# A change to a kernel

A Trainium2 kernel in Tile. Each change is traced through the code before it is run; then its result is given, and at the end why.

## The inputs

From the reference program:

~~~python
D_MODEL = 2048
BATCH = 1
SEQ = 256
DEPTH = 1
HEAD_DIM = 128
N_HEADS_TOTAL = D_MODEL // HEAD_DIM
N_HEADS_MOBA = N_HEADS_TOTAL // 2
N_HEADS_SB = N_HEADS_TOTAL - N_HEADS_MOBA
W_MOBA = N_HEADS_MOBA * HEAD_DIM
W_SB = N_HEADS_SB * HEAD_DIM
D_MIX = W_MOBA + W_SB
D_FF = -(-8 * D_MODEL // (3 * 256)) * 256
MOBA_BLOCK = 256
MOBA_TOPK = 3
MOBA_Q_CHUNK = 32
SB_Q_BLOCK = 128
ROPE_THETA = 500000.0
ROT_DIM = HEAD_DIM // 4
RMS_EPS = 1e-6
FFN_RES_SCALE = 0.5
kernel_name = "hybrid_moba_stickbreaking_macaron_block"
_drawn_inputs = setup_inputs
def setup_inputs(seed: int = 0) -> dict:
    key = jax.random.key(seed)
    ks = jax.random.split(key, 20)
    def w(k, shape, fan_in):
        return jax.random.normal(k, shape, jnp.float32) * (fan_in ** -0.5)
    def gain(k, n):
        return 1.0 + 0.02 * jax.random.normal(k, (DEPTH, n), jnp.float32)
    return {
        "x": jax.random.normal(ks[0], (BATCH, SEQ, D_MODEL), jnp.float32),
        "ffn1_pre_g": gain(ks[1], D_MODEL),
        "ffn1_w_gate": w(ks[2], (DEPTH, D_MODEL, D_FF), D_MODEL),
        "ffn1_w_up": w(ks[3], (DEPTH, D_MODEL, D_FF), D_MODEL),
        "ffn1_w_down": w(ks[4], (DEPTH, D_FF, D_MODEL), D_FF),
        "ffn1_post_g": gain(ks[5], D_MODEL),
        "mix_pre_g": gain(ks[6], D_MODEL),
        "w_in": w(ks[7], (DEPTH, D_MODEL, 3 * D_MIX), D_MODEL),
        "moba_out_g": gain(ks[8], W_MOBA),
        "sb_out_g": gain(ks[9], W_SB),
        "w_out": w(ks[10], (DEPTH, D_MIX, D_MODEL), D_MIX),
        "mix_post_g": gain(ks[11], D_MODEL),
        "ffn2_pre_g": gain(ks[12], D_MODEL),
        "ffn2_w_gate": w(ks[13], (DEPTH, D_MODEL, D_FF), D_MODEL),
        "ffn2_w_up": w(ks[14], (DEPTH, D_MODEL, D_FF), D_MODEL),
        "ffn2_w_down": w(ks[15], (DEPTH, D_FF, D_MODEL), D_FF),
        "ffn2_post_g": gain(ks[16], D_MODEL),
    }
def setup_inputs(seed=0):
    import zlib
    import numpy as np
    out = dict(_drawn_inputs(seed))
    spreads = {}
    factors = {'ffn1_pre_g': 3.313,
     'ffn1_post_g': 4.795,
     'mix_pre_g': 2.767,
     'moba_out_g': 24.58,
     'sb_out_g': 23.548,
     'mix_post_g': 11.931,
     'ffn2_pre_g': 20.59,
     'ffn2_post_g': 36.637}
    for name, (base, spread) in spreads.items():
        noise = np.random.default_rng([zlib.crc32(name.encode()), seed]).standard_normal(out[name].shape)
        drawn = base * np.exp(spread * noise) if base else spread * noise
        out[name] = __import__('jax').numpy.asarray(drawn.astype(out[name].dtype))
    for name, factor in factors.items():
        out[name] = (out[name] * factor).astype(out[name].dtype)
    return out
~~~

## The kernel

This version passes the check below. Parts that the changes do not touch are left out, as marked.

~~~python
from collections import deque
from contextlib import ExitStack
import numpy as np
import concourse.bass as bass
import concourse.tile as tile
from concourse import mybir
from concourse._compat import with_exitstack
F32 = mybir.dt.float32
F32R = mybir.dt.float32r
I32 = mybir.dt.int32
AF = mybir.ActivationFunctionType
ALU = mybir.AluOpType
AX = mybir.AxisListType
P = 128
T = 256
NT = T // P
D = 2048
KD = D // P
FF = 5632
KF = FF // P
HD = 128
NH = 8
CH = 512
NC = D // CH
ROT = 32
# ... lines 26 to 30 left out
G_MIXPRE, G_F2PRE, G_MOBA, G_SB, G_END = 0, 16, 32, 40, 48
M_TRI, M_NEGD, M_NEGS, M_COS, M_SIN, M_END = 0, 128, 512, 896, 1152, 1408
def constants():
# ... lines 34 to 37 left out
    above = np.where(i[None, :] > i[:, None], np.float32(NEG), np.float32(0))
    upto = np.where(i[None, :] <= i[:, None], np.float32(NEG), np.float32(0))
    for b in (0, 2 * P):
        m[:, M_NEGD + b:M_NEGD + b + P] = above
        m[:, M_NEGS + b:M_NEGS + b + P] = upto
    freq = np.float32(THETA) ** (-np.arange(0, ROT, 2, dtype=np.float32) / np.float32(ROT))
    ang = (np.arange(T, dtype=np.float32)[:, None] * freq.astype(np.float32)[None, :]).T
    cos, sin = np.cos(ang), np.sin(ang)
    m[:ROT, M_COS:M_COS + T] = np.concatenate([cos, cos])
    m[:ROT, M_SIN:M_SIN + T] = np.concatenate([-sin, sin])
    return c, m
class Weights:
    RAW, PARTS, WIDTH = 3, 4, 1024
    def __init__(self, nc, pool):
# ... lines 52 to 72 stand in the diff
            q = quarters(raw)
            eng.tensor_sub(q[:, 0], q[:, 0], q[:, 1])
            eng.tensor_sub(q[:, 1], q[:, 3], q[:, 1])
        def second(raw):
            q = quarters(raw)
            eng.tensor_add(q[:, 3], q[:, 3], q[:, 0])
            eng.tensor_sub(q[:, 2], q[:, 2], q[:, 3])
        return [
            self.piece(b, 2, CH, lambda raw: quarters(raw)[:, 0::3], first),
            self.piece(b, 1, CH, lambda raw: quarters(raw)[:, 2:3], second),
            self.piece(b, 2, CH, lambda raw: quarters(raw)[:, :2], None),
            self.piece(b, 2, CH, lambda raw: quarters(raw)[:, 2:], None),
# ... lines 85 to 94 stand in the diff
        n = self.split
        b, nk, cols, of, then = self.pieces[n]
        self.load_to(b)
        raw = of(self.raw[b])
        hi = self.pool.tile([P, nk, cols], F32R, tag="whi", name=f"whi{n}", bufs=self.PARTS)
        lo = self.pool.tile([P, nk, cols], F32R, tag="wlo", name=f"wlo{n}", bufs=self.PARTS)
        self.nc.scalar.copy(hi, raw)
        self.parts[n] = (hi, lo, nk)
        self.split += 1
        def low(eng, k0=0, k1=nk):
            eng.tensor_sub(lo[:, k0:k1], raw[:, k0:k1], hi[:, k0:k1].bitcast(F32))
            if then:
                then(self.raw[b])
        return low, lambda eng: low(eng, 0, nk // 2), lambda eng: low(eng, nk // 2, nk)
# ... lines 109 to 111 left out
    def get(self, i, ahead=PARTS - 1):
        self.split_to(i + ahead)
        self.load_to(self.pieces[i][0] + self.RAW - 1)
        return self.parts.pop(i)
class Slots:
    def __init__(self, pool, n):
        self.pool, self.free, self.of = pool, deque(range(n)), {}
    def take(self, shape, dtype, name):
        i = self.free.popleft()
        t = self.pool.tile(shape, dtype, tag=f"s{i}", name=name)
        self.of[name] = i
        return t
    def give(self, *names):
        for n in names:
            self.free.append(self.of.pop(n))
# ... lines 127 to 144 stand in the diff
        if todo:
            run_all(todo.popleft())
    def later(n, *steps):
        while len(todo) <= n:
            todo.append([])
        todo[n].extend(steps)
    def run_all(steps):
        for f in steps:
            f()
# ... lines 154 to 160 stand in the diff
                for c in range(4):
                    for j, w in ((0, wg), (1, wu)):
                        step = 2 if (n, c, j) == (1, 0, 0) else 4
                        plan["gu", n, fp] += [
                            (j, 4 * c + s * step, i) for s, i in enumerate(W.add(w, 4 * c, 4, c0, 2 * P, step))
                        ]
            else:
                plan["gu", n, fp] = [
# ... lines 169 to 186 stand in the diff
        out = []
        for c0, cols in ((0, 2 * CH), (2 * CH, CH), (3 * CH, CH)):
            nk = 2048 // cols
            out.append([])
            for k in range(0, len(ks), nk):
                ids = W.add(w, ks[k], nk, c0, cols)
                out[-1] += [(k + m * nk // 2, i) for m, i in enumerate(ids)]
        return out
    def plan_v(g):
        for half in range(2):
            c0 = (g * 3 * NH + 2 * NH) * P + half * 512
            plan["v", g, half] = [
                (4 * b + 2 * s, i) for b in range(4) for s, i in enumerate(W.add(a["w_in"], 4 * b, 4, c0, 512))
            ]
    def plan_qk(g):
        for hp in range(NH // 2):
            for j in range(2):
                c0 = (g * 3 * NH + j * NH + 2 * hp) * P
# ... lines 205 to 217 left out
    ident = const.tile([P, P], F32, name="ident")
    graw1 = tmp.tile([KD, P], F32, tag="acc", name="graw1")
    graw = tmp.tile([G_END, P], F32, tag="acc", name="graw")
    xn = const.tile([P, NT, D], F32, name="xn")
    xv = a["x"].rearrange("(t p) d -> p t d", p=P)
# ... lines 223 to 227 left out
    W.load_to(0)
    load_x(0, 1)
    W.load_to(1)
    load_x(1, 0)
    load_x(1, 1)
    W.load_to(2)
    for c in (2, 3):
        for t in range(NT):
            load_x(c, t)
    for off, name in ((G_MIXPRE, "mix_pre_g"), (G_F2PRE, "ffn2_pre_g"), (G_MOBA, "moba_out_g"), (G_SB, "sb_out_g")):
        g = a[name].rearrange("o (k p) -> (o k) p", p=P)
        nc.gpsimd.dma_start(graw[off:off + g.shape[0], :], g)
    G1 = const.tile([P, KD], F32, name="G1")
# ... lines 241 to 256 stand in the diff
    def weave(xs, ys):
        for m in range(max(len(xs), len(ys))):
            run_all(xs[m:m + 1])
            run_all(ys[m:m + 1])
    def rsqrt(v, s):
        h, u, y = (s[:, j:j + 1] for j in range(3))
        more = [
            lambda: nc.vector.tensor_scalar(u, y, y, h, op0=ALU.mult, op1=ALU.mult),
            lambda: nc.vector.scalar_tensor_tensor(y, u, 1.5, y, op0=ALU.add, op1=ALU.mult),
        ]
        return y, [
            lambda: nc.vector.tensor_scalar(y.bitcast(I32), v.bitcast(I32), -0.5, RSQRT0, op0=ALU.mult, op1=ALU.add),
            lambda: nc.vector.tensor_scalar_mul(h, v, -0.5),
        ] + more * 3
    class RowSq:
        def __init__(self, name, half=False):
            self.name, self.m = name, 4.0 if half else 1.0
            self.ss = tmp.tile([P, NT, NC], F32, tag="ssq", name=f"ssq_{name}")
        def add(self, t, c, src):
            d = tmp.tile([P, CH], F32, tag="sq", name="sqd", bufs=1)
            nc.scalar.activation(d, src, AF.Square, accum_out=self.ss[:, t, c:c + 1])
        def rstd(self, t):
            s = tmp.tile([P, 6], F32, tag="st", name=f"rs_{self.name}{t}", bufs=6)
            tot, base, v = (s[:, j:j + 1] for j in (3, 4, 5))
            y, steps = rsqrt(v, s)
            return y, [
                lambda: nc.vector.reduce_sum(tot, self.ss[:, t, :NC - 1], axis=AX.X),
                lambda: nc.vector.tensor_scalar(base, tot, self.m / D, self.m * EPS, op0=ALU.mult, op1=ALU.add),
            ], [
                lambda: nc.vector.tensor_scalar(v, self.ss[:, t, NC - 1:], self.m / D, base, op0=ALU.mult, op1=ALU.add),
            ] + steps
    class FeatSq:
        def __init__(self, name):
            self.name, self.n = name, 0
            self.acc = tmp.tile([P, T], F32, tag="acc", name=f"acc_{name}")
        def add(self, src):
            if self.n == 0:
                nc.scalar.activation(self.acc, src, AF.Square)
            else:
                sq = tmp.tile([P, T], F32, tag="right", name="sqf")
                nc.scalar.activation(sq, src, AF.Square)
                nc.gpsimd.tensor_add(self.acc, self.acc, sq)
            self.n += 1
        def rstd(self, n):
# ... lines 301 to 304 left out
            steps = []
            for t in range(NT):
                s = tmp.tile([P, 6], F32, tag="st", name=f"rs_{self.name}{t}", bufs=6)
                nc.vector.tensor_scalar(s[:, 4:5], ps[:, t:t + 1], 1.0 / n, EPS, op0=ALU.mult, op1=ALU.add)
                y, more = rsqrt(s[:, 4:5], s)
# ... lines 310 to 320 left out
    def split_rows(dst, src, gain):
        return (
            lambda: nc.scalar.activation(dst[:, 0, :], src, AF.Copy, scale=gain),
            lambda: nc.vector.scalar_tensor_tensor(
                dst[:, 1, :], src, gain, dst[:, 0, :].bitcast(F32), op0=ALU.mult, op1=ALU.subtract),
        )
    class Pre:
        def __init__(self, gains, name, post=None):
            self.names = [f"xg_{name}{m}" for m in range(KD // 2)]
            self.xg = [slots.take([P, 2, 2, T], F32R, x) for x in self.names]
            self.gains, self.name, self.post = gains, name, post
            self.sq = RowSq(f"pre_{name}")
            self.ready = set()
# ... lines 334 to 339 left out
        def turn(self, c, ts=(0, 1), n=2):
# ... lines 341 to 344 left out
            for b in range(4 // n):
# ... lines 346 to 350 left out
                for j, k in enumerate(ks):
                    dst = self.x(k)[:, :, slice(ts[0] * P, (ts[-1] + 1) * P)]
# ... lines 353 to 370 left out
    def mm_feat(ps, k0, part, xs, only=None):
        hi, lo, nk = part
# ... lines 373 to 388 left out
    def mm_tok(ps, part, j, x, t, first, last, terms=(0, 1, 2)):
        hi, lo, _ = part
        xh, xl = (x[:, s, t * P:(t + 1) * P] for s in range(2))
# ... lines 392 to 396 left out
    def product(name, pieces, x_of, done, cs, end=None):
        ps = [[bank(f"{name}_{t}{c}") for c in cs] for t in range(NT)]
        def mm(t, piece, part):
            k0 = piece[0]
            last = piece is pieces[-1]
            for j in range(part[2]):
                mm_tok(ps[t], part, j, x_of(k0 + j), t, k0 + j == 0, last and j == part[2] - 1)
# ... lines 404 to 418 left out
    def take_over(pre, mm, ids, need):
        after, los = pre.pending
# ... lines 421 to 430 left out
        else:
            _, low0, low1 = W.split_next()
# ... lines 433 to 452 left out
        _, low0, low1 = W.split_next()
# ... lines 454 to 468 left out
        ps = bank("warm")
        for _ in range(n):
# ... lines 471 to 490 left out
    def handover(post, make):
        def end(done, mm):
# ... lines 493 to 496 left out
            before, after = post.column(0)
# ... lines 498 to 500 left out
            _, low0, low1 = W.split_next()
# ... lines 502 to 505 left out
            before, after = post.column(1)
            run_all(before)
            pre.update(1, 0)
            mm(1, 1)
            W.split_next()[0](nc.gpsimd)
            mm(1, 2)
            done[1]()
            his, los = pre.turn(0, (0,))
            run_all(his)
            pre.pending = after, [lambda: None] * 2 + los
        return end
    def join(ps, tag):
        t = tmp.tile([P, T], F32, tag="right", name="right")
        nc.scalar.copy(t, ps[:, T:])
        s = tmp.tile([P, T], F32, tag=tag, name=tag)
# ... lines 521 to 530 stand in the diff
            return before, after
        def update(self, c, t, eng=None):
            x, f = xn[:, t, c * CH:(c + 1) * CH], self.fg[c][:, t]
            if eng is None:
                nc.vector.scalar_tensor_tensor(x, f, self.z[t], x, op0=ALU.mult, op1=ALU.add)
# ... lines 536 to 551 stand in the diff
    def ffn(n, pre, row_name, end_of):
# ... lines 553 to 584 stand in the diff
                nc.vector.tensor_mul(s, s, pre.R)
                nc.scalar.activation(s, s, AF.Silu)
                g.append(s)
            return run
        def up(ps, g, ft):
            def run():
                u = join(ps, "u")
                nc.vector.tensor_mul(u, u, pre.R)
                put_h(ft // 2, ft % 2, u, g[0])
            return run
        def first_pair(banks, ids):
            mm = lambda m, part, t=None: mm_feat(banks(ids[m][0]), ids[m][1], part, xs, t)
            if pre.post:
                first = 3
                take_over(pre, mm, [i for _, _, i in ids], 4)
            else:
                first = 2
                start(pre, mm, ids)
            sq = list(range(NC))
            for m in range(first, len(ids)):
                j, k0, i = ids[m]
                hi, lo, nk = W.get(i, 0)
                W.split_to(i + 1)
                if j == 1 and k0 + nk < KD:
                    mm(m, (hi, lo, 1))
                    pre.group((k0 + nk) // 4)
                    mm_feat(banks(j), k0 + 1, (hi[:, 1:], lo[:, 1:], nk - 1), xs)
                else:
                    pre.squares(sq.pop(0))
                    mm(m, (hi, lo, nk))
            for c in sq:
                pre.squares(c)
# ... lines 617 to 638 stand in the diff
                        for f in range(2):
                            later(f, gate(ps[0][f], gs[f]))
                    step()
            for f in range(2):
                if last:
                    later(f, up(ps[1][f], gs[f], 2 * fp + f))
# ... lines 645 to 725 stand in the diff
                                self.plain(x[:, j], part, j, t, (0,))
# ... lines 727 to 748 stand in the diff
    def next_pre(key, *args):
        def make():
            mix[key] = Pre(*args)
            return mix[key]
        return make
    def end_f1(post):
# ... lines 755 to 766 stand in the diff
        if (g, h // 2) not in qks:
            qks[g, h // 2] = slots.take([P, 2, 2, T], F32, f"qk{g}{h // 2}")
        return qks[g, h // 2][:, h % 2]
    def om(k):
        if k // 2 not in oms:
            oms[k // 2] = slots.take([P, 2, 2, T], F32R, f"om{k // 2}")
        return oms[k // 2][:, k % 2]
    cum = [slots.take([P, 7 * P], F32R, f"cum{m}") for m in range(2)]
    sps = [x[:, :6 * P].rearrange("p (m c) -> p m c", m=2) for x in cum]
    triR, onesR = (x[:, 6 * P:] for x in cum)
    nc.scalar.copy(onesR, ones)
    soft = const.tile([P, 3 * P], F32, name="soft")
    at = []
    swap = [(i + ROT // 2) % ROT for i in range(ROT)]
    def project_v(g, half):
        pv = {}
        def mm(m, part, ts):
            for t in ts:
                if t not in pv:
                    pv[t] = bank(f"pv{g}{half}{t}")
                for terms in ((0, 1), (2,)):
                    for j in range(part[2]):
                        k = ids[m][0] + j
                        mm_tok([pv[t]], part, j, pre.x(k), t, k == 0, k == KD - 1, terms)
        ids = plan["v", g, half]
        rest = 0
        if (g, half) == (1, 0):
            rest = 3
            take_over(pre, lambda m, part, t: mm(m, part, (t,)), [i for _, i in ids], 2)
        for m in range(rest, len(ids)):
            part = W.get(ids[m][1])
            mm(m, part, (0,))
            if rest and m in (3, 5):
                pre.group((m + 1) // 2)
            mm(m, part, (1,))
            step()
        if rest:
            for c in range(NC):
# ... lines 805 to 811 stand in the diff
        vts[g, half] = slots.take([P, NT, 512], F32, f"vt{g}{half}")
        for t in range(NT):
            nc.scalar.activation(vts[g, half][:, t], pv[t], AF.Copy, scale=pre.z[t])
    def put_qk(ps, g, j, h):
        def run():
            s = join(ps, "g")
            q = qk(g, h)[:, j, :]
            nc.vector.tensor_mul(q, s, pre.R)
            if g == 0:
                sh = tmp.tile([ROT, T], F32, tag="right", name="sh")
                nc.vector.stream_shuffle(sh, q[:ROT], swap)
                nc.gpsimd.tensor_mul(sh, sh, sinv)
                nc.gpsimd.tensor_mul(q[:ROT], q[:ROT], cosv)
                nc.gpsimd.tensor_add(q[:ROT], q[:ROT], sh)
        return run
    def out_head(g, h, p, ss):
        def run():
            po = bank(f"po{g}{h}")
            v = vts[g, h // 4][:, :, (h % 4) * HD:(h % 4 + 1) * HD]
            nc.tensor.matmul(po[:, :T], v[:, 0, :], p[:, :T], start=True, stop=False)
            nc.tensor.matmul(po[:, P:T], v[:, 1, :], p[:, T:], start=False, stop=True)
            nc.scalar.copy(qk(g, h)[:, 0, :], po[:, :T])
            ss.add(po[:, :T])
# ... lines 835 to 866 left out
    def stick(h, ss):
        q, k = (qk(1, h)[:, j, :] for j in range(2))
        z, e = weights_of(1, h), soft
        def logs():
# ... lines 871 to 878 left out
            hi, lo = (sps[h % 2][:, m] for m in range(2))
# ... lines 880 to 890 left out
    sums = [FeatSq("a"), FeatSq("b")]
    def norm(g, start):
        z, R = [], []
        def scale(h):
            def run():
                k = g * NH + h
                t = tmp.tile([P, T], F32, tag="u", name="on")
                hi, lo = om(k)[:, 0], om(k)[:, 1]
                c = G_MOBA + k
                nc.vector.scalar_tensor_tensor(t, qk(g, h)[:, 0, :], G[:, c:c + 1], R[0], op0=ALU.mult, op1=ALU.mult)
                nc.scalar.copy(hi, t)
                nc.vector.tensor_sub(lo, t, hi.bitcast(F32))
# ... lines 903 to 907 left out
    def project_qk(g, head):
        outs = []
        for hp in range(NH // 2):
# ... lines 911 to 916 left out
            for f in range(2):
                first, second, out = head(2 * hp + f, sums[g])
                later(1 + f + (g == 0), first)
                later(4 + f + (g == 0), second)
                if g == 1:
                    later(6 + f, out)
                else:
                    outs.append(out)
        return outs
    for half in range(2):
        project_v(1, half)
    slots.give(*post1.names)
    project_qk(1, stick)
    norm(1, 9)
    outs = project_qk(0, moba)
    for half in range(2):
        project_v(0, half)
        for f in range(4):
# ... lines 935 to 950 stand in the diff
        nc.sync.dma_start(ov[:, t, c * CH:(c + 1) * CH], xn[:, t, c * CH:(c + 1) * CH])
    def end_f2(post):
        def end(done, mm):
            ordered()
            for m in range(3):
                mm(0, m)
            done[0]()
            post.hold(NC - 1, 0)
            for steps in post.column(0):
                run_all(steps)
            post.finish()
            for m in range(3):
                mm(1, m)
# ... lines 964 to 966 left out
            before, after = post.column(1)
# ... lines 968 to 1003 left out
~~~

## The check

Each version is built for the chip and then run in the instruction-level simulator with its race detector on. The run must end, and the outputs must be finite and agree with the reference within bounds. A version can fail by a data race, a semaphore race, a deadlock, NaN or inf, wrong values, a read of memory that it has not written, or a refusal by the build. The simulator fills memory that was never written with NaN and refuses most reads of bytes that still belong to an earlier tile. Tile gives a tile its slot at its first write; tiles of one tag take their slots in the order in which the code first writes them, while other ready work may be reordered; a deadlock over slots is found when the kernel is built. The race detector takes semaphore waits and drains, with what follows from them, as order. Queue order serves between TensorE's matmuls and transposes, except in the row-tile case below; on another engine it does not order a compute instruction's write after an earlier compute instruction's read, whatever the distance. It also counts as data races, when nothing orders them, two engines on one PSUM bank and 32-partition quadrant, reads included; two matmuls from different row tiles of one tiling mode into one bank and quadrant; and two Pool instructions in which different Q7 cores both read or both write the same 16 partitions, the cores being counted from each operand's start partition. A wait on an engine's compute instruction covers its earlier compute instructions. Most reads of SBUF or PSUM bytes last written under another tensor's name are refused, padding included.

## Change 1, to the kernel above

~~~diff
--- before.py
+++ after.py
@@ -52,21 +52,23 @@
         self.nc, self.pool = nc, pool
         self.blocks, self.raw, self.pieces, self.parts = [], {}, [], {}
         self.loaded = self.split = 0
-    def block(self, w, k0, nk, c0, cols, step=None):
-        src = w[k0 * P:(k0 + nk) * P, c0:c0 + cols].rearrange("(k p) f -> p k f", p=P)
-        self.blocks.append((src, nk, cols, step or nk))
+    def block(self, ws, k0, nk, c0, cols, step=None):
+        srcs = [w[k0 * P:(k0 + nk) * P, c0:c0 + cols].rearrange("(k p) f -> p k f", p=P) for w in ws]
+        self.blocks.append((srcs, nk, cols, step or nk))
         return len(self.blocks) - 1
     def piece(self, *args):
         self.pieces.append(args)
         return len(self.pieces) - 1
     def add(self, w, k0, nk, c0, cols, step=None):
-        b = self.block(w, k0, nk, c0, cols, step)
+        ws = w if isinstance(w, tuple) else (w,)
+        b = self.block(ws, k0, nk, c0, cols // len(ws), step)
         step = step or self.WIDTH // cols
         def part(k, n):
             return lambda raw: raw[:, k:k + n, :]
         return [self.piece(b, min(step, nk - k), cols, part(k, min(step, nk - k)), None) for k in range(0, nk, step)]
     def add_sums(self, w, k0, c0):
-        b = self.block(w, k0, 2, c0, 2 * CH)
+        ws = w if isinstance(w, tuple) else (w,)
+        b = self.block(ws, k0, 2, c0, 2 * CH // len(ws))
         quarters = lambda raw: raw.rearrange("p k (c f) -> p (k c) f", c=2)
         eng = self.nc.vector
         def first(raw):
@@ -85,10 +87,11 @@
         ]
     def load_to(self, i):
         while self.loaded <= min(i, len(self.blocks) - 1):
-            src, nk, cols, step = self.blocks[self.loaded]
-            t = self.pool.tile([P, nk, cols], F32, tag="raw", name=f"raw{self.loaded}", bufs=self.RAW)
+            srcs, nk, cols, step = self.blocks[self.loaded]
+            t = self.pool.tile([P, nk, cols * len(srcs)], F32, tag="raw", name=f"raw{self.loaded}", bufs=self.RAW)
             for k in range(0, nk, step):
-                self.nc.sync.dma_start(t[:, k:k + step], src[:, k:k + step])
+                for m, src in enumerate(srcs):
+                    self.nc.sync.dma_start(t[:, k:k + step, m * cols:(m + 1) * cols], src[:, k:k + step])
             self.raw[self.loaded] = t
             self.loaded += 1
     def split_next(self):
@@ -127,18 +130,27 @@
 A11, A12, A22, S1, S3, S2, S4 = range(7)
 TERMS = (((0, A11, "1"), (1, S4, "3")), ((0, A12, "2"),), ((0, S1, "5"), (1, S3, "7")), ((0, A22, "4"), (1, S2, "6")))
 PLAIN = (("2", "3"), ("4", "X"))
-BY_SUMS = (0, 2, 4, 6)
-KP = KF // 4
+X_SUMS = (1, 4)
+FIRST, BLOCKS = 1, (6, 11)
+HALVES = (
+    ((0, 2, 1, 4, 3, 6, 5, 8, 7, 9, 10, 11), (2, 4, 6, 8), ()),
+    ((13, 12, 15, 14, 17, 16, 18), (12, 14, 16), (19, 20, 21)),
+)
+H_SUMS = HALVES[0][1] + HALVES[1][1]
 @with_exitstack
 def hybrid_layer(ctx: ExitStack, tc: tile.TileContext, a):
     nc = tc.nc
     const = ctx.enter_context(tc.tile_pool(name="const", bufs=1))
-    slots = Slots(ctx.enter_context(tc.tile_pool(name="slots", bufs=1)), 28)
+    slots = Slots(ctx.enter_context(tc.tile_pool(name="slots", bufs=1)), 30)
     wpool = ctx.enter_context(tc.tile_pool(name="wpool", bufs=2))
     tmp = ctx.enter_context(tc.tile_pool(name="tmp", bufs=2))
-    psum = ctx.enter_context(tc.tile_pool(name="psum", bufs=8, space=bass.MemoryType.PSUM))
+    psum = ctx.enter_context(tc.tile_pool(name="psum", bufs=1, space=bass.MemoryType.PSUM))
+    turns = deque(range(8))
+    def bank_at(i, name):
+        return psum.tile([P, 512], F32, tag=f"ps{i}", name=name)
     def bank(name):
-        return psum.tile([P, 512], F32, tag="ps", name=name)
+        turns.rotate(-1)
+        return bank_at(turns[-1], name)
     W = Weights(nc, wpool)
     todo = deque()
     def step():
@@ -154,7 +166,7 @@
     plan = {}
     def plan_ffn(n):
         wg, wu, wd = (a[f"ffn{n}_w_{x}"] for x in ("gate", "up", "down"))
-        for fp in range(KF // 2):
+        for fp in range(2 * FIRST):
             c0 = fp * 2 * P
             if fp == 0:
                 plan["gu", n, fp] = []
@@ -169,18 +181,24 @@
                     (j, 8 * b + 4 * s, i) for j, w in ((0, wg), (1, wu)) for b in range(2)
                     for s, i in enumerate(W.add(w, 8 * b, 8, c0, 2 * P))
                 ]
-            if fp % KP == KP - 1:
-                plan_down(n, fp // KP, wd)
+        for half in range(2):
+            for u in range(BLOCKS[half - 1] if half else FIRST, BLOCKS[half]):
+                plan["block", n, u] = [
+                    (q, W.add_sums((wg, wu), 2 * q, u * CH) if q in X_SUMS else W.add((wg, wu), 2 * q, 2, u * CH, 2 * CH))
+                    for q in range(KD // 2)
+                ]
+            plan_down(n, half, wd)
     def plan_down(n, half, w):
+        pairs, sums, tail = HALVES[half]
         for u in range(2):
-            end = KP - 3 if (half, u) == (1, 1) else KP
-            plan["down", n, half, u] = []
-            for p in range(end):
-                k, c0 = 2 * (half * KP + p), u * 2 * CH
-                plan["down", n, half, u].append((p, W.add_sums(w, k, c0) if p in BY_SUMS else W.add(w, k, 2, c0, 2 * CH)))
-        if half == 1:
+            c0 = u * 2 * CH
+            plan["down", n, half, u] = [
+                (p, W.add_sums(w, 2 * p, c0) if p in sums else W.add(w, 2 * p, 2, c0, 2 * CH))
+                for p in (pairs if u == 1 else pairs + tail)
+            ]
+        if tail:
             for c in (2, 3):
-                k = 2 * (half * KP + KP - 3)
+                k = 2 * tail[0]
                 plan["tail", n, c] = W.add(w, k, 4, c * CH, CH) + W.add(w, k + 4, 2, c * CH, CH)
     def plan_rows(w, ks):
         ks = list(ks)
@@ -241,16 +259,20 @@
     G = const.tile([P, G_END], F32, name="G")
     ones = const.tile([P, P], F32, name="ones")
     nc.vector.memset(ones, 1.0)
-    def turn_gains(dst, src, n):
-        gp = bank("gp")
+    def turn_gains(dst, src, n, at=None):
+        gp = bank("gp") if at is None else bank_at(at, "gp")
         nc.tensor.transpose(gp[:, :n], src, ident[:n, :n])
         nc.vector.tensor_copy(dst, gp[:, :n])
-    def row_gain(name):
-        g = a[name]
-        t = const.tile([P, D], F32, tag="rows", name=f"r_{name}")
-        tc.keep_in_program_order(
-            nc.sync.dma_start(t, bass.AP(tensor=g.tensor, offset=g.offset, ap=[[0, P], [1, D]])))
-        return t
+    class RowGain:
+        def __init__(self, name):
+            g = a[name]
+            self.names = [f"r_{name}{m}" for m in range(2)]
+            self.t = [slots.take([P, 2, CH], F32, x) for x in self.names]
+            for m in range(2):
+                src = bass.AP(tensor=g.tensor, offset=g.offset + 2 * m * CH, ap=[[0, P], [CH, 2], [1, CH]])
+                tc.keep_in_program_order(nc.sync.dma_start(self.t[m], src))
+        def chunk(self, c):
+            return self.t[c // 2][:, c % 2]
     order = ExitStack()
     def ordered():
         order.enter_context(tc.manual_schedule(engines={nc.tensor.engine, nc.vector.engine, nc.scalar.engine, nc.gpsimd.engine}))
@@ -521,10 +543,10 @@
         nc.vector.tensor_add(s, ps[:, :T], t)
         return s
     class Post:
-        def __init__(self, name, rows, half=False):
+        def __init__(self, name, half=False):
             self.names = [f"fg_{name}{c}" for c in range(NC)]
             self.fg = [slots.take([P, NT, CH], F32, x) for x in self.names]
-            self.rows, self.sq = rows, RowSq(f"post_{name}", half)
+            self.rows, self.sq = None, RowSq(f"post_{name}", half)
             self.z, self.late = {}, []
         def column(self, t):
             self.z[t], before, after = self.sq.rstd(t)
@@ -536,16 +558,14 @@
             else:
                 nc.scalar.activation(f, f, AF.Copy, scale=self.z[t])
                 nc.gpsimd.tensor_add(x, x, f)
-        def row(self, c):
-            return self.rows[:, c * CH:(c + 1) * CH]
         def take(self, t, c, src):
             self.sq.add(t, c, src)
-            self.late.append(((c, t), lambda: nc.vector.tensor_mul(self.fg[c][:, t], src, self.row(c))))
+            self.late.append(((c, t), lambda: nc.vector.tensor_mul(self.fg[c][:, t], src, self.rows.chunk(c))))
             if c < NC - 1:
                 self.finish()
         def hold(self, c, t):
             f = self.fg[c][:, t]
-            self.late = [x for x in self.late if x[0] != (c, t)] + [((c, t), lambda: nc.gpsimd.tensor_mul(f, f, self.row(c)))]
+            self.late = [x for x in self.late if x[0] != (c, t)] + [((c, t), lambda: nc.gpsimd.tensor_mul(f, f, self.rows.chunk(c)))]
         def finish(self, n=4):
             run_all([f for _, f in self.late[:n]])
             self.late = self.late[n:]
@@ -553,32 +573,12 @@
         xs = pre.x
         hx = {}
         def put_h(p, f, u, g):
-            if p % KP not in BY_SUMS:
-                if f == 0:
-                    hx[p] = slots.take([P, 2, 2, T], F32R, f"h{n}_{p}")
-                d = hx[p][:, f]
-                nc.vector.tensor_mul(u, u, g)
-                nc.scalar.copy(d[:, 0, :], u)
-                nc.vector.tensor_sub(d[:, 1, :], u, d[:, 0, :].bitcast(F32))
-                return
             if f == 0:
-                hx["raw"] = slots.take([P, 8, P], F32, f"hr{n}_{p}")
-            r = hx["raw"]
-            r2 = r[:, 0::7] if f == 0 else r[:, 1:3]
-            nc.vector.tensor_mul(r2, u.rearrange("p (t c) -> p t c", t=2), g.rearrange("p (t c) -> p t c", t=2))
-            if f == 1:
-                later(0, lambda: sum_h(p, r))
-        def sum_h(p, r):
-            a21 = r[:, 7]
-            nc.vector.tensor_add(r[:, S1], a21, r[:, A22])
-            nc.vector.tensor_sub(r[:, S3], r[:, A11], a21)
-            nc.vector.tensor_sub(r[:, S2], r[:, S1], r[:, A11])
-            nc.vector.tensor_sub(r[:, S4], r[:, A12], r[:, S2])
-            hi, lo = (slots.take([P, 7, P], F32R, f"h{m}{n}_{p}") for m in ("i", "o"))
-            nc.scalar.copy(hi, r[:, :7])
-            nc.vector.tensor_sub(lo, r[:, :7], hi.bitcast(F32))
-            hx[p] = (hi, lo)
-            slots.give(f"hr{n}_{p}")
+                hx[p] = slots.take([P, 2, 2, T], F32R, f"h{n}_{p}")
+            d = hx[p][:, f]
+            nc.vector.tensor_mul(u, u, g)
+            nc.scalar.copy(d[:, 0, :], u)
+            nc.vector.tensor_sub(d[:, 1, :], u, d[:, 0, :].bitcast(F32))
         def gate(ps, g):
             def run():
                 s = join(ps, "g")
@@ -617,22 +617,70 @@
             order.close()
             if pre.post:
                 slots.give(*pre.post.names)
+                for c in range(NC):
+                    for t in range(NT):
+                        sl = slice(c * CH, (c + 1) * CH)
+                        nc.gpsimd.dma_start(kept[:, t, sl], xn[:, t, sl])
             pre.columns()
             later(0, pre.spread)
+        def sums_of(r, name):
+            a21 = r[:, 7]
+            nc.vector.tensor_add(r[:, S1], a21, r[:, A22])
+            nc.vector.tensor_sub(r[:, S3], r[:, A11], a21)
+            nc.vector.tensor_sub(r[:, S2], r[:, S1], r[:, A11])
+            nc.vector.tensor_sub(r[:, S4], r[:, A12], r[:, S2])
+            hi, lo = (slots.take([P, 7, P], F32R, f"{name}{m}") for m in "hl")
+            nc.scalar.copy(hi, r[:, :7])
+            nc.vector.tensor_sub(lo, r[:, :7], hi.bitcast(F32))
+            return hi, lo
+        def give(x, name):
+            slots.give(*((f"{name}h", f"{name}l") if isinstance(x, tuple) else (name,)))
+        xx = {}
+        def scale_x(c):
+            for t in range(NT):
+                x = xn[:, t, c * CH:(c + 1) * CH]
+                nc.scalar.activation(x, x, AF.Copy, scale=pre.z[t])
+        def put_x(q, i):
+            ps = bank_at(i, f"xt{n}{q}")
+            for j in range(2):
+                for t in range(NT):
+                    m = 2 * j + t
+                    k = 2 * q + j
+                    nc.tensor.transpose(ps[:, m * P:(m + 1) * P], xn[:, t, k * P:(k + 1) * P], ident)
+            name = f"x{n}_{q}"
+            gains = [pre.gains[:, 2 * q + j:2 * q + j + 1] for j in range(2)]
+            if q in X_SUMS:
+                r = slots.take([P, 8, P], F32, f"r{name}")
+                p4 = ps.rearrange("p (m c) -> p m c", c=P)
+                nc.scalar.activation(r[:, 0::7], p4[:, :2], AF.Copy, scale=gains[0])
+                nc.scalar.activation(r[:, 1:3], p4[:, 2:], AF.Copy, scale=gains[1])
+                xx[q] = sums_of(r, name)
+                slots.give(f"r{name}")
+            else:
+                xx[q] = slots.take([P, 2, 2, T], F32R, name)
+                for j in range(2):
+                    for f in split_rows(xx[q][:, j], ps[:, j * T:(j + 1) * T], gains[j]):
+                        f()
         def gate_up(fp):
-            ps = {}
             ids = plan["gu", n, fp]
             gs = [[], []]
-            last = fp % KP == KP - 1
+            last = fp == 2 * FIRST - 1
+            ps = {}
             def banks(j):
                 if j not in ps:
                     ps[j] = [bank(f"p{j}{n}_{fp}_{f}") for f in range(2)]
                 return ps[j]
-            if (n, fp) == (1, 2):
-                turn_gains(G, graw, G_END)
             if fp == 0:
                 first_pair(banks, ids)
             else:
+                banks(0), banks(1)
+                free = list(turns)[:4]
+                for c in range(NC):
+                    later(c, lambda c=c: scale_x(c))
+                if n == 1:
+                    later(5, lambda: turn_gains(G, graw, G_END, free[3]))
+                for q in range(KD // 2):
+                    later(5 + q // 3, lambda q=q: put_x(q, free[q % 4]))
                 for m, (j, k0, i) in enumerate(ids):
                     mm_feat(banks(j), k0, W.get(i), xs)
                     if last and m == len(ids) // 2 - 1:
@@ -645,81 +693,133 @@
                 else:
                     later(2 * f + (fp == 0), gate(ps[0][f], gs[f]))
                     later(2 * f + 1 + (fp == 0), up(ps[1][f], gs[f], 2 * fp + f))
-        class Down:
-            def __init__(self, half, u):
-                self.half, self.c = half, (2 * u, 2 * u + 1)
+        class Block:
+            def __init__(self, name, pairs, xs, sums, more=0):
+                self.name, self.pairs, self.xs, self.sums = name, pairs, xs, sums
                 self.ps, self.done = {}, {}
-                self.pairs = plan["down", n, half, u]
-                sums = len(BY_SUMS)
-                self.n = {x: 3 * sums for x in "1234567"}
-                self.n["X"] = 0
-                for x in "234X":
-                    self.n[x] += 6 * (KP - sums)
+                self.at = dict(zip("324X1576", turns))
+                turns.extend([self.at[x] for x in "1576324X"])
+                for _ in range(8):
+                    turns.popleft()
+                by_sums = len([p for p, _ in pairs if p in sums])
+                plain = len(pairs) + more - by_sums
+                self.n = {x: 3 * by_sums * (x != "X") + 6 * plain * (x in "234X") for x in "1234567X"}
             def mm(self, x, y, w):
                 if x not in self.ps:
-                    self.ps[x] = bank(f"d{n}{self.half}{self.c[0]}_{x}")
+                    self.ps[x] = bank_at(self.at[x], f"{self.name}_{x}")
                     self.done[x] = 0
                 m = self.done[x] = self.done[x] + 1
                 nc.tensor.matmul(self.ps[x], y, w, start=m == 1, stop=m == self.n[x])
-            def sums(self, xh, xl, part, terms):
+            def by_sums(self, x, part, terms):
+                xh, xl = x
                 hi, lo, _ = part
                 for y, w in ((xh, hi), (xh, lo), (xl, hi)):
-                    for j, s, x in terms:
-                        self.mm(x, y[:, s], w[:, j])
-            def plain(self, x, part, j, t, chunks=(0, 1), w0=0):
+                    for j, s, b in terms:
+                        self.mm(b, y[:, s], w[:, j])
+            def plain(self, x, part, j, t, chunks=(0, 1)):
                 hi, lo, _ = part
                 xh, xl = (x[:, s, t * P:(t + 1) * P] for s in range(2))
                 for y, w in ((xh, hi), (xh, lo), (xl, hi)):
                     for m, c in enumerate(chunks):
                         self.mm(PLAIN[t][c], y, w[:, j, m * CH:(m + 1) * CH])
-            def run(self):
+            def run(self, first, middle, after):
+                last = [p for p, _ in self.pairs if p in self.sums][-1]
                 for p, ids in self.pairs:
-                    q = self.half * KP + p
                     for m, i in enumerate(ids):
                         part = W.get(i)
-                        if p in BY_SUMS:
-                            self.sums(*hx[q], part, TERMS[m])
+                        if p in self.sums:
+                            self.by_sums(self.xs[p], part, TERMS[m])
                         else:
                             for t in range(NT):
-                                self.plain(hx[q][:, m], part, 0, t)
+                                self.plain(self.xs[p][:, m], part, 0, t, (0, 1))
                         step()
-                    if p == BY_SUMS[-1]:
-                        self.middle()
-                    if self.c[0]:
-                        slots.give(*([f"hi{n}_{q}", f"ho{n}_{q}"] if p in BY_SUMS else [f"h{n}_{q}"]))
+                    if p == self.pairs[0][0]:
+                        run_all(first)
+                        first.clear()
+                    if p == last:
+                        for m, f in enumerate(middle):
+                            later(m, f)
+                    after(p)
+            def joins(self, a, b, c, d):
+                def first():
+                    nc.scalar.copy(a, self.ps["1"])
+                    nc.vector.tensor_add(b, self.ps["6"], a)
+                    nc.vector.tensor_sub(c, b, self.ps["5"])
+                def second():
+                    nc.vector.tensor_add(d, self.ps["7"], c)
+                    nc.vector.tensor_add(b, self.ps["7"], b)
+                return [first, second]
+            def join(self, x, c, t):
+                nc.vector.tensor_add(x, self.ps[PLAIN[t][c]], x)
+        waiting = []
+        def gate_up_block(u):
+            tg = [xn[:, 0, m * CH:(m + 1) * CH] for m in range(NC)]
+            blk = Block(f"b{n}{u}", plan["block", n, u], xx, X_SUMS)
+            blk.run(waiting, blk.joins(*(tg[m] for m in (0, 2, 1, 3))), lambda p: None)
+            for c, t in ((1, 0), (0, 0), (0, 1), (1, 1)):
+                blk.join(tg[2 * t + c], c, t)
+            for t in range(NT):
+                g, h = tg[2 * t], tg[2 * t + 1]
+                nc.scalar.activation(g, g, AF.Silu)
+                later(t, lambda g=g, h=h: nc.vector.tensor_mul(h, h, g))
+            waiting.append(lambda: turn_h(u, tg))
+        def turn_h(u, tg):
+            at = list(turns)[2:4]
+            for m in range(2):
+                p = 2 * u + m
+                name = f"h{n}_{p}"
+                ps = bank_at(at[m], f"ht{n}{p}")
+                p4 = ps.rearrange("p (m c) -> p m c", c=P)
+                for j in range(2):
+                    for t in range(NT):
+                        k = 2 * m + j
+                        nc.tensor.transpose(p4[:, 2 * j + t], tg[2 * t + 1][:, k * P:(k + 1) * P], ident)
+                if p in H_SUMS:
+                    r = xn[:, 1, m * 8 * P:(m + 1) * 8 * P].rearrange("p (m c) -> p m c", c=P)
+                    nc.scalar.copy(r[:, 0::7], p4[:, :2])
+                    nc.scalar.copy(r[:, 1:3], p4[:, 2:])
+                    later(m, lambda p=p, r=r, name=name: hx.__setitem__(p, sums_of(r, name)))
+                else:
+                    hx[p] = slots.take([P, 2, 2, T], F32R, name)
+                    v = ps.rearrange("p (j t) -> p j t", j=2)
+                    nc.scalar.copy(hx[p][:, :, 0], v)
+                    nc.vector.tensor_sub(hx[p][:, :, 1], v, hx[p][:, :, 0].bitcast(F32))
+        class Down(Block):
+            def __init__(self, half, u):
+                pairs, sums, tail = HALVES[half]
+                super().__init__(f"d{n}{half}{u}", plan["down", n, half, u], hx, sums, len(tail) * u)
+                self.half, self.u, self.c = half, u, (2 * u, 2 * u + 1)
             def place(self, c, t):
                 return post.fg[self.c[c]][:, t]
-            def middle(self):
+            def go(self):
                 f11, f12, f21, f22 = (self.place(c, t) for t in range(2) for c in range(2))
-                ps = self.ps
                 if self.half == 0:
-                    a, b, c, d = f11, f21, f12, f22
+                    steps = self.joins(f11, f21, f12, f22)
                 else:
-                    (a, b), (c, d) = ([x[:, m] for m in range(2)] for x in more)
-                later(0, lambda: nc.scalar.copy(a, ps["1"]), lambda: nc.vector.tensor_add(b, ps["6"], a),
-                      lambda: nc.vector.tensor_sub(c, b, ps["5"]))
-                later(1, lambda: nc.vector.tensor_add(d, ps["7"], c), lambda: nc.vector.tensor_add(b, ps["7"], b))
-                if self.half:
-                    later(1, lambda: nc.vector.tensor_add(f11, f11, a), lambda: nc.vector.tensor_add(f12, f12, c))
-                    later(2, lambda: nc.vector.tensor_add(f21, f21, b), lambda: nc.vector.tensor_add(f22, f22, d))
+                    a, b, c, d = (x[:, m] for x in more for m in range(2))
+                    steps = self.joins(a, b, c, d)
+                    def add(*pairs):
+                        for x, y in pairs:
+                            nc.vector.tensor_add(x, x, y)
+                    steps[1:] = [lambda s=steps[1]: (s(), add((f11, a), (f12, c))), lambda: add((f21, b), (f22, d))]
+                self.run(waiting, steps, lambda p: self.u and give(hx[p], f"h{n}_{p}"))
             def finish(self, c, t):
                 f = self.place(c, t)
-                nc.vector.tensor_add(f, self.ps[PLAIN[t][c]], f)
+                self.join(f, c, t)
                 if self.half:
                     post.take(t, self.c[c], f)
             def tail(self, end):
-                k = 2 * KP - 6
                 for c in range(2):
-                    pieces = [(m, hx[KF // 2 - 3 + m], i) for m, i in enumerate(plan["tail", n, 2 + c])]
+                    pieces = [(hx[HALVES[1][2][m]], i) for m, i in enumerate(plan["tail", n, 2 + c])]
                     if c == 1:
-                        held = [(x, W.get(i, 2 - m)) for m, x, i in pieces]
+                        held = [(x, W.get(i, 2 - m)) for m, (x, i) in enumerate(pieces)]
                         def mm(t, m):
                             x, part = held[m]
                             for j in range(2):
                                 self.plain(x[:, j], part, j, t, (1,))
                         end([lambda t=t: self.finish(1, t) for t in range(NT)], mm)
                         break
-                    for m, x, i in pieces:
+                    for x, i in pieces:
                         part = W.get(i)
                         for t in range(NT):
                             for j in range(2):
@@ -727,22 +827,35 @@
                         step()
                     for t in range(NT):
                         self.finish(0, t)
+        if n == 1:
+            kept = xv
+        else:
+            kept = tc.dram_tile([P, NT, D], F32, name="kept")
+        for fp in range(2 * FIRST):
+            gate_up(fp)
+        slots.give(*pre.names)
         for half in range(2):
-            for fp in range(half * KP, (half + 1) * KP):
-                gate_up(fp)
+            for u in range(BLOCKS[half - 1] if half else FIRST, BLOCKS[half]):
+                gate_up_block(u)
             if half == 0:
-                post = Post(f"f{n}", row_gain(row_name), half=True)
+                post = Post(f"f{n}", half=True)
             else:
-                slots.give(*pre.names)
+                for q, x in xx.items():
+                    give(x, f"x{n}_{q}")
                 more = [slots.take([P, 2, CH], F32, f"more{n}{m}") for m in range(2)]
+                post.rows = RowGain(row_name)
+                for c in range(NC):
+                    for t in range(NT):
+                        sl = slice(c * CH, (c + 1) * CH)
+                        later(8 + c, lambda t=t, sl=sl: nc.gpsimd.dma_start(xn[:, t, sl], kept[:, t, sl]))
             for u in range(2):
                 d = Down(half, u)
-                d.run()
+                d.go()
                 if (half, u) != (1, 1):
                     for c, t in ((1, 0), (0, 0), (0, 1), (1, 1)):
                         d.finish(c, t)
         d.tail(end_of(post))
-        slots.give(*(f"more{n}{m}" for m in range(2)), *(f"h{n}_{KF // 2 - 3 + m}" for m in range(3)))
+        slots.give(*(f"more{n}{m}" for m in range(2)), *(f"h{n}_{p}" for p in HALVES[1][2]), *post.rows.names)
         return post
     pre1 = Pre(G1, "f1")
     mix = {}
@@ -755,12 +868,13 @@
         return handover(post, next_pre("pre", G[:, G_MIXPRE:G_MIXPRE + KD], "mix", post))
     post1 = ffn(1, pre1, "ffn1_post_g", end_f1)
     pre = mix["pre"]
-    mixc = const.tile([P, M_END], F32, tag="rows", name="mixc")
-    tri = mixc[:, M_TRI:M_TRI + P]
-    negd = mixc[:, M_NEGD:M_NEGD + 3 * P]
-    negs = mixc[:, M_NEGS:M_NEGS + 3 * P]
-    cosv = mixc[:ROT, M_COS:M_COS + T]
-    sinv = mixc[:ROT, M_SIN:M_SIN + T]
+    masks = slots.take([P, M_COS], F32, "masks")
+    rots = slots.take([P, M_END - M_COS], F32, "rots")
+    tri = masks[:, M_TRI:M_TRI + P]
+    negd = masks[:, M_NEGD:M_NEGD + 3 * P]
+    negs = masks[:, M_NEGS:M_NEGS + 3 * P]
+    cosv = rots[:ROT, :T]
+    sinv = rots[:ROT, T:]
     xs = pre.x
     qks, vts, oms = {}, {}, {}
     def qk(g, h):
@@ -805,7 +919,8 @@
                 pre.squares(c)
             nc.scalar.preload_act_table_set("natural_log_exp_and_others")
             order.close()
-            nc.gpsimd.dma_start(mixc, a["mconsts"])
+            nc.gpsimd.dma_start(masks, a["mconsts"][:, :M_COS])
+            nc.gpsimd.dma_start(rots, a["mconsts"][:, M_COS:])
             nc.scalar.copy(triR, tri)
             pre.columns()
             later(0, pre.spread)
@@ -935,16 +1050,18 @@
             later(f // (1 + half), outs[4 * half + f])
     norm(0, 2)
     slots.give(*pre.names)
-    post = Post("mix", row_gain("mix_post_g"))
+    post = Post("mix")
+    post.rows = RowGain("mix_post_g")
     order_o = [g * NH + h for g in (1, 0) for h in range(NH)]
     def end_mix(post):
         end = handover(post, next_pre("pre2", G[:, G_F2PRE:G_F2PRE + KD], "f2", post))
         def run(*args):
-            slots.give(*(f"qk{g}{hp}" for g in range(2) for hp in range(NH // 2)))
+            slots.give(*(f"qk{g}{hp}" for g in range(2) for hp in range(NH // 2)), "masks", "rots")
             end(*args)
         return run
     products("pw", plan["o"], lambda k: om(order_o[k]), post, end_mix(post))
-    slots.give(*(f"om{m}" for m in range(NH)), *(f"vt{g}{half}" for g in range(2) for half in range(2)), "at0", "at1")
+    slots.give(*(f"om{m}" for m in range(NH)), *(f"vt{g}{half}" for g in range(2) for half in range(2)), "at0", "at1",
+               *post.rows.names)
     ov = a["out"].rearrange("(t p) d -> p t d", p=P)
     def put(post, c, t, eng=None):
         post.update(c, t, eng)
~~~

### Trace

1. The hunks, in diff order.
 - `Weights`: a block may take a tuple of weights. `load_to` fills one `raw` tile by column ranges; tags and sizes stay.
 - Constants: `X_SUMS`, `HALVES`, `H_SUMS`. `slots` goes from 28 to 30. PSUM becomes eight tags `ps0`..`ps7` of one buffer, chosen by the deque `turns`.
 - `plan_ffn`/`plan_down`: two feature-major pairs, then blocks u=1..10 holding gate and up together.
 - `RowGain`, two slots, replaces the const tag `rows`. `Post` uses `rows.chunk`.
 - `put_h` loses its sums; `sums_of`, `scale_x`, `put_x` and the DRAM buffer `kept` are new.
 - `Block`, `gate_up_block`, `turn_h` and `Down` are rewritten; `xn` becomes scratch and is reloaded.
 - `mixc` becomes slots `masks` and `rots`; the gives at the end of the mixer change.

2. Weights. `add((wg, wu), 2 * q, 2, u * CH, 2 * CH)` passes 512 columns per source, and `load_to` allocates `cols * len(srcs)` = 1024. The DMAs write columns 0..511 and 512..1023, so every byte is written. Pieces keep `cols` = 1024 and step 1. The last u is 10, columns 5120..5631, inside 5632. In `add_sums`, the quarters are gate k0, up k0, gate k1, up k1, as the four-quadrant product needs.

3. Does the plan order match use? The plan is fp 0,1; blocks 1..5; down half 0; blocks 6..10; down half 1; tail. Execution follows the same order. Half 0 lists pairs 0..11 once each, half 1 lists 12..18 plus 19..21. For u=1 the tail is rows 38..43: pieces of 2, 2 and 2, three ids for three pairs. They match.

4. Scaling `xn` in place. `scale_x(c)` runs at steps 0..3 of fp 1, `put_x` at steps 5, 6 and 7. Each `W.add(w, 8b, 8, c0, 2P)` gives two pieces, so fp 1 has 8 ids and 8 steps; all run before `slots.give(*pre.names)`. The product x·z, transposed and times the gain, is the normalized input. For n=1 the gain `G1` exists; `G` is turned at step 5 into `free[3]`, before q=3 reuses that bank, and its copy is in line.

5. Layout of `put_x` sums: `r[:, 0::7]` receives t=0,1 of j=0 into entries 0 and 7 (A11, A21); `r[:, 1:3]` receives A12, A22. That agrees with `a21 = r[:, 7]` and the `A` constants. These four entries are written before the sums.

6. Matmul counts. Block: two sum pairs and six plain. Banks 1,5,7,6 expect 6; 2,3,4 expect 6+36; X expects 36. `by_sums` issues three per term and each plain piece three per bank, two pieces per pair: 36. `Down(1,1)` has 3 sum pairs, 4 plain, `more`=3: X expects 42, given by 24 and then 18 in the tail. So start and stop fall on the first and last matmul.

7. Bank turnover. With A then B, B's 3,2,4,X take A's 1,5,7,6, and B's 1,5,7,6 take A's 3,2,4,X. A's 1,5,7,6 are read by the joins, queued after the last sum pair q=4, with six steps left. A's others are read straight after `run`. B's q=0 is plain, so it touches only 3,2,4,X. `turn_h` runs after pair 0 and picks `turns[2:4]`, B's 7 and 6, not yet written; its reads are in line before q=1 writes them. Half 0 begins with pair 0 and half 1 with 13, both plain. Block 1 takes fp 1's up banks as 5 and 7; `later(f, up(...))` reads them in pair 0.

8. `turn_h` needs the product. `later(t, ...tensor_mul(h, h, g))` is queued at indices 0 and 1; pair 0 has two ids and two steps, so both precede the transposes. Sums for p even go through `later(0, ...)`; the first consumer comes in `Down`, a block or more later. p=10,11 and 20,21 use no sums and stand late in their lists.

9. Do fixed tags make `bank()` wait on a held accumulator? In `first_pair` for n=1, gate takes 2 banks in `start` and up takes 2; groups 1, 2, 3 follow while both are held. The bank calls inside `group`, `turn` and `start` are left out. Two per group would reach the gate banks at the ninth call. The earlier allocator was one tag of eight, and whether it rotates or hands out any freed bank is not printed. This remains the open risk, unproved.

10. Slots. Peak at `Down(0)`: xx 6 + 2·2 = 10, h 12 + 4 = 16, fg 4: 30 exactly. While `put_x` runs: 8 + 10 + 1 raw + at most one h = 20. Half 1 before the gives: 10 + 4 + 11 = 25. Mixer end: qk 8, om 8, vt 4, at 2, masks and rots 2, post 4, rows 2: 30. The lines releasing `cum` are left out; the earlier 28 slots forced that release before FFN 2, whose earlier peak was 27.

11. Are `rows` slots given too soon? They are given after the tail while the last row multiply may come in `take_over`. Slots are FIFO: about 18 are free, with the row slots among the last; only masks, rots and the two `cum` are taken before `take_over`. No reuse overtakes the read.

12. Space. Two slots at 4096 bytes add 8192; removing `rows`, 2048·4 = 8192, cancels it. `masks` is 896·4 = 3584 and `rots` 2048 bytes, both within a slot. The two mask DMAs write every column before use; cos and sin map to `rots` columns 0..255 and 256..511.

13. Restoring `xn`. For n=1 `kept` is the input; for n=2 the Pool DMAs store `xn` after the updates and before `scale_x`. Reload is at steps 8..11 of `Down(1,0)`, after `turn_h` at step 2; that pass has 26 steps, so it ends before the residual add. `xn` and `kept` are tracked tiles, so their DMAs get semaphore waits.

14. Operand rules. Each vector add takes at most one PSUM input; Pool touches only SBUF and DRAM, since `hold` multiplies `f` by a slot. The transposes of `put_x` and `turn_h` write fp32 to whole 128-column ranges of one bank.

15. Weighing: the arithmetic, counts and slot totals close. The riskiest new access is `turn_h` writing banks `turns[2:4]`, closed by the plain first pair and in-line copies. The main doubt is `bank()` rotation around held accumulators, a deadlock if the omitted calls exceed eight. The printed lines do not establish it, so a pass is the likelier forecast.

Verdict before the run: it passes the check (chance of passing: 62 in 100).

### Result

The version deadlocked.

~~~text
DeadlockException: Deadlock detected!
Tile xt_f120_272 (needed by I-273, InstMatmult from kernel.py::372) is waiting for a slot of tag 'ps7' of pool 'psum' (bufs=1); all of that tag's slots are held by p01_0_0_150.
Tile raw8_368 (needed by I-369, InstDMACopy from kernel.py::94) is waiting for a slot of tag 'raw' of pool 'wpool' (bufs=3); all of that tag's slots are held by raw5_262, raw6_302, raw7_328.
If the tiles on a line above must be live at the same time, raise bufs= for their tag or give some of them another tag.
  line 1117, in kernel: with tile.TileContext(nc) as tc:
~~~

## Why change 1 failed

Another version passed the same check. Against the failing version (the hunks that bear on the fault; 5 others are left out):

~~~diff
--- before.py
+++ after.py
@@ -144,13 +144,9 @@
     slots = Slots(ctx.enter_context(tc.tile_pool(name="slots", bufs=1)), 30)
     wpool = ctx.enter_context(tc.tile_pool(name="wpool", bufs=2))
     tmp = ctx.enter_context(tc.tile_pool(name="tmp", bufs=2))
-    psum = ctx.enter_context(tc.tile_pool(name="psum", bufs=1, space=bass.MemoryType.PSUM))
-    turns = deque(range(8))
-    def bank_at(i, name):
-        return psum.tile([P, 512], F32, tag=f"ps{i}", name=name)
+    psum = ctx.enter_context(tc.tile_pool(name="psum", bufs=8, space=bass.MemoryType.PSUM))
     def bank(name):
-        turns.rotate(-1)
-        return bank_at(turns[-1], name)
+        return psum.tile([P, 512], F32, tag="ps", name=name)
     W = Weights(nc, wpool)
     todo = deque()
     def step():
~~~

The new `bank` pins each call to one bank. `turns.rotate(-1)` and `turns[-1]` hand out `ps0` to `ps7` in fixed rotation, each tag with `bufs=1`, whether or not that bank is free. `p01_0_0` is a gate accumulator of the first pair and took `ps7`. A multiple of eight calls later, most likely the eighth, `xt_f120` got `ps7` again. By its name it is a transpose in `Pre.turn` for chunk 2, reached from `pre.group`.

The gate accumulator ends only after products over all of `KD`, which need that chunk's transposed features. The transpose therefore waits for the accumulator and the accumulator for the transpose. The `raw8` line likely follows: `raw5` to `raw7` stay held because later work cannot proceed.

The rule is in the message and the code: a one-buffer tag gives its slot again only when its holder is released. The kernel before the change had one tag `ps` with `bufs=8`, so a transpose could take any bank already freed while the accumulators stayed live.

Hunk 1 of the repair restores exactly that and removes the cause rather than hiding it.

On a chip. The build stops while the instructions are being ordered, so no program exists and nothing reaches a chip.

The trace in hindsight. Step 9 went wrong. It found the rotation, wrote "Two per group would reach the gate banks at the ninth call", then closed with "This remains the open risk, unproved". It also looked to the earlier allocator, whose behaviour did not matter: `turns.rotate(-1)` is printed and skips nothing.

The count was available. `turn` has `n=2` and `for b in range(4 // n)`, so two groups of two k-tiles; two tiles of 256 fp32 columns fill one 512-column bank. `first_pair` for n=1 calls `pre.group` for 1, 2 and 3 while four accumulators are live. Four plus two plus two is eight, so the next call lands on `p01_0_0`, at chunk 3 by the printed calls alone. The message shows chunk 2, so two further calls probably lie in unprinted lines.

Step 15 forecast a pass although nothing had closed this doubt. Its threshold, "if the omitted calls exceed eight", was also wrong: the four accumulators take four of the eight turns, so the fifth omitted call after `p01_0_0` already comes round to its tag. The remaining totals, such as 30 slots in step 10, recount correctly. No second fault was named.

To carry over. When a shared pool of PSUM buffers becomes fixed one-buffer tags handed out in rotation, count the allocations made while each accumulator is still open. If the rotation returns to its tag for work that the accumulator itself needs, the schedule cannot finish, however many other banks are free.
